# A change to a kernel

A Trainium2 kernel in raw Bass. Each change is traced through the code before it is run; then its result is given, and at the end why.

## The inputs

From the reference program:

~~~python
D_MODEL = 1024
BATCH = 1
SEQ = 256
DEPTH = 2
HEAD_DIM = 64
ROT_DIM = HEAD_DIM // 4
ROPE_THETA = 500000.0
NORM_EPS = 1e-6
NEG_INF = -1e30
Q_BLOCK = 128
NSA_HEADS = 8
NSA_GROUPS = 2
NSA_HPG = NSA_HEADS // NSA_GROUPS
CMP_LEN = 32
CMP_STRIDE = 16
CMP_HIDDEN = 256
SLC_LEN = 64
SLC_TOPN = 8
WINDOW = 256
SB_HEADS = 8
GLA_HEADS = 4
GLA_DK = 64
GLA_DV = 128
GLA_RANK = 16
GLA_TAU = 16.0
GLA_CHUNK = 64
FOX_HEADS = 8
BRANCH_WIDTH = 512
N_BRANCH = 4
D_FF = 4 * D_MODEL
NSA_QW = NSA_HEADS * HEAD_DIM
NSA_KVW = NSA_GROUPS * HEAD_DIM
SB_W = SB_HEADS * HEAD_DIM
FOX_W = FOX_HEADS * HEAD_DIM
SPLITS = (NSA_QW, NSA_KVW, NSA_KVW, NSA_KVW, NSA_KVW, NSA_KVW, NSA_KVW, NSA_HEADS * 3,
          SB_W, SB_W, SB_W,
          GLA_HEADS * GLA_DK, GLA_HEADS * GLA_DK, GLA_HEADS * GLA_DV, GLA_RANK, GLA_HEADS * GLA_DV,
          FOX_W, FOX_W, FOX_W, FOX_HEADS,
          N_BRANCH * D_MODEL)
D_IN = sum(SPLITS)
GRID_W = 64
CTX_LEN = 256
N_MIXERS = 2
GQA_HEADS = 16
def setup_inputs(seed=0):
    out = dict(first_inputs(seed))
    for name, value in second_inputs(seed + 1).items():
        if name != "x":
            out[name + "_2"] = value
    return out
def setup_inputs(seed=0):
    import zlib
    import numpy as np
    out = dict(_drawn_inputs(seed))
    spreads = {}
    factors = {'b_gate': 8.0,
     'nsa_cmp_pos_k': 8.0,
     'nsa_cmp_pos_v': 2.741,
     'gla_b_alpha': 3.336,
     'gla_norm': 6.631,
     'fox_b_f': 2.712,
     'norm_final': 2.959,
     'ctx_2': 3.538,
     'gqa_q_norm_2': 8.0,
     'gqa_k_norm_2': 8.0,
     'mla_q_norm_2': 8.0,
     'mla_kv_norm_2': 8.0}
    for name, (base, spread) in spreads.items():
        noise = np.random.default_rng([zlib.crc32(name.encode()), seed]).standard_normal(out[name].shape)
        drawn = base * np.exp(spread * noise) if base else spread * noise
        out[name] = jnp.asarray(drawn.astype(out[name].dtype))
    for name, factor in factors.items():
        out[name] = (out[name] * factor).astype(out[name].dtype)
    return out
~~~

## The kernel

This version passes the check below. Parts that the changes do not touch are left out, as marked.

~~~python
from contextlib import ExitStack
import numpy as np
import concourse.bass as bass
from concourse import mybir
F32, BF16, I32, U16 = mybir.dt.float32, mybir.dt.bfloat16, mybir.dt.int32, mybir.dt.uint16
F32R = mybir.dt.float32r
ACT = mybir.ActivationFunctionType
ALU = mybir.AluOpType
AX = mybir.AxisListType
P = 128
D, S, DEPTH = 1024, 256, 2
KD = D // P
TT = S // P
HD = 64
# ... lines 15 to 25 left out
HEADS, KV_HEADS = 16, 4
# ... lines 27 to 38 left out
SLOT = 528 * KD
N_SLOTS = 4
SPLIT_HALF = 2 * D
# ... lines 42 to 62 left out
    seen = np.stack([end[None, :] <= (tt * P + i)[:, None] for tt in range(TT)], 1).reshape(P, -1)
# ... lines 64 to 98 left out
    at, parts, n = {}, [], 0
    for name, a in tables.items():
        at[name] = (n, a.shape[1])
# ... lines 102 to 109 left out
        self.full = sem(label + "_full")
# ... lines 111 to 113 left out
    def claim(self, pe, name):
        i = self.order[name]
        assert i == self.filled, (name, i, self.filled)
        self.filled += 1
        if i >= self.n:
            pe.wait_ge(self.free_sems[i % self.n], i // self.n)
        return self.bank(name)
    def arrived(self, eng, name):
        eng.wait_ge(self.full, self.order[name] + 1)
        return self.bank(name)
    def taken(self, eng, *names):
        for name in names:
            i = self.order[name]
            eng.wait_ge(self.free_sems[i % self.n], i // self.n + 1)
    def free(self, name):
        return self.free_sems[self.order[name] % self.n]
class Weights:
    def __init__(self, sem, label, ring, slots, tiles, before={}):
        self.tiles, self.ring, self.slots, self.before = tiles, ring, slots, before
        self.order = {tile[0]: i for i, tile in enumerate(tiles)}
        self.loaded = [sem(f"{label}_loaded{s}") for s in range(N_SLOTS)]
        count, self.ready, held, self.last = [0] * N_SLOTS, [], {}, []
        for i, (_, _, _, sources, _) in enumerate(tiles):
            count[slots[i]] += 16 * len(sources)
            self.ready.append(count[slots[i]])
            self.last.append(held.get(slots[i]))
            held[slots[i]] = i
    def slot(self, i):
        _, k, n, _, _ = self.tiles[i]
        return self.ring[:, self.slots[i], 0:k * n].rearrange("p (k n) -> p k n", k=k)
    def load(self, sp, first=0, stop=None):
        for i, (name, _, _, sources, _) in list(enumerate(self.tiles))[first:stop]:
            if self.last[i] is not None:
                sp.wait_ge(*self.tiles[self.last[i]][4])
            if name in self.before:
                sp.wait_ge(*self.before[name])
            for part, src in sources:
                sp.dma_start(self.slot(i)[part], src).then_inc(self.loaded[self.slots[i]], 16)
    def arrived(self, pe, name):
        i = self.order[name]
        pe.wait_ge(self.loaded[self.slots[i]], self.ready[i])
        return self.slot(i)
class Split:
    def __init__(self, sem, label, weights, ring_low, buffers, parts, freed):
        self.weights, self.ring_low, self.buffers, self.freed, self.parts = weights, ring_low, buffers, freed, parts
        self.order = {part[0:2]: i for i, part in enumerate(parts)}
        self.high_made, self.cut = sem(label + "_high_made"), sem(label + "_cut")
    def part(self, i, low):
        name, _, axis, start, size = self.parts[i]
        at = self.weights.order[name]
        _, k, n, _, _ = self.weights.tiles[at]
        slot = self.weights.slots[at]
        slot = self.ring_low[slot][:, 0:k * n] if low else self.weights.ring[:, slot, 0:k * n]
        tile = slot.rearrange("p (k n) -> p k n", k=k)
        return tile[:, start:start + size, :] if axis == "k" else tile[:, :, start:start + size]
    def high(self, i):
        _, k, n = self.part(i, True).shape
        return self.buffers[i % len(self.buffers)][:, 0:k * n].rearrange("p (k n) -> p k n", k=k)
    def round_high(self, nc, pool, i):
        self.weights.arrived(pool, self.parts[i][0])
        if i >= len(self.buffers):
            pool.wait_ge(*self.freed[i - len(self.buffers)])
        nc.gpsimd.tensor_copy(self.high(i), self.part(i, False)).then_inc(self.high_made, 1)
    def make_low(self, nc, dve, *which):
        for i in which:
            if i < len(self.parts):
                dve.wait_ge(self.high_made, i + 1)
                nc.vector.tensor_tensor(self.part(i, True), self.part(i, False), self.high(i).bitcast(F32), ALU.subtract)\
                    .then_inc(self.cut, 1)
    def arrived(self, pe, name, which):
        i = self.order[name, which]
        pe.wait_ge(self.cut, i + 1)
        return self.high(i), self.part(i, True)
def product(nc, out, a, b, start, stop):
    nc.tensor.matmul(out, a[0], b[1], start=start, stop=False)
    nc.tensor.matmul(out, a[1], b[0], start=False, stop=False)
    return nc.tensor.matmul(out, a[0], b[0], start=False, stop=stop)
class Chain:
    def __init__(self, eng, sem):
        self.eng, self.sem, self.n = eng, sem, 0
# ... lines 194 to 198 left out
    def __init__(self, whole, at=0):
        self.whole, self.at = whole, at
    def take(self, *dims):
        n = int(np.prod(dims))
        part = self.whole[:, self.at:self.at + n]
        self.at += -(-n // 8) * 8
        assert self.at <= self.whole.shape[1], ("SBUF work space", self.at)
        if len(dims) == 1:
            return part
        names = "abcde"[:len(dims)]
        spec = f"p ({' '.join(names)}) -> p {' '.join(names)}"
        return part.rearrange(spec, **{c: d for c, d in zip(names, dims)})
def first_layer(nc, l, T, dram, out, sem, chip):
# ... lines 212 to 216 left out
    hT = work.take(KD, S)
# ... lines 218 to 244 left out
    yT = work.take(4 * 4, S)
# ... lines 246 to 268 left out
    rounded = chip["rounded"]
# ... lines 270 to 274 left out
    hT_low = rounded("hT_low", after_hT - KD * S, KD, S)
# ... lines 276 to 287 left out
    ident, one, eps = K("ident"), K("one"), K("eps")
# ... lines 289 to 296 left out
    NJ = len(jobs)
    PAIRS = NJ // 2
# ... lines 299 to 327 left out
    PROJ = Banks(sem, "proj", chip["psum"][0:2], proj_uses)
# ... lines 329 to 332 left out
    OT = Banks(sem, "out", chip["psum"][6:8],
               ["go0", "go1"] + [f"o_{k}{c}" for c in range(HALF_HEADS) for k in ("nsa", "fox", "sb")]
               + ["down2", "down3"])
    def done(name):
        return PROJ.full, PROJ.order[name] + 1
# ... lines 338 to 345 left out
        for at, n in enumerate(BRANCHES):
# ... lines 347 to 366 left out
    tiles = [*q_tiles, cmp_tile, in_tile("kwg", KS0 + 256, 280, "vwg"), in_tile("kvs", KS0, 256, "vs"),
# ... lines 368 to 388 left out
    W = Weights(sem, "w", chip["ring"], slots, tiles, {"up1": done("wo11")})
# ... lines 390 to 404 left out
    Y = Split(sem, "in", W, chip["ring_low"], chip["ring_high"], parts, freed)
    halves = [(f"up{i}", b, "n", 2 * P * b, 2 * P) for i in range(8) for b in range(2)]
    halves += [(f"down{i}", b, "k", 2 * b, 2) for i in range(8) for b in range(2)]
    X = Split(sem, "ff", W, chip["ring_low"], early_high + late_high, halves,
# ... lines 409 to 444 left out
    with nc.Block() as block:
        @block.sync
        def _(sp):
# ... lines 448 to 459 left out
            sp.wait_ge(*done("xT3"))
            sp.dma_start(wk1_sb, wk1).then_inc(wk1_in, 16)
            W.load(sp, 3, back_at)
            sp.wait_ge(*done("g31"))
# ... lines 464 to 467 left out
        def _(pe):
            def mm(out, lhsT, rhs, start, stop):
                return nc.tensor.matmul(out, lhsT, rhs, start=start, stop=stop)
# ... lines 471 to 473 left out
            def gemm_T(out, w, cols):
                for k in range(KD):
                    last = product(nc, out, [part[:, k, cols] for part in w], [part[:, k, :] for part in mixer_x],
                                   k == 0, k == KD - 1)
                return last
# ... lines 479 to 525 left out
            gemm_T(ps[:, 0:S], w, slice(0, P)).then_inc(PROJ.full, 1)
# ... lines 527 to 558 left out
            gemm_T(PROJ.claim(pe, "ga")[0:GLA_RANK, 0:S], Y.arrived(pe, "glag", 0), slice(0, GLA_RANK)).then_inc(PROJ.full, 1)
# ... lines 560 to 647 left out
            for t in range(TT):
# ... lines 649 to 654 left out
                last.then_inc(OT.full, 1)
# ... lines 656 to 711 left out
            def output(m):
# ... lines 713 to 732 left out
                if last_of:
                    last.then_inc(OT.full, 1)
# ... lines 735 to 743 left out
            def filler(i):
                w = Y.arrived(pe, f"gate{i // 4}", i % 4 // 2 * 256)
                ps = PROJ.claim(pe, f"g{i}")
                gemm_T(ps[:, 0:S], w, slice(i % 2 * P, i % 2 * P + P)).then_inc(PROJ.full, 1)
# ... lines 748 to 822 left out
            for i in range(8):
                for b in range(2):
                    w = X.arrived(pe, f"down{i}", b)
                    pe.wait_ge(hidden_ready, 2 * i + b + 1)
                    for k in range(2):
                        c = 4 * i + 2 * b + k
                        for t in range(TT):
                            for h in range(2):
                                last = product(nc, downs[2 * t + h][:, :], [part[:, c, t * P:(t + 1) * P] for part in (hidden_high, hidden_low)],
                                               [part[:, k, 512 * h:512 * h + 512] for part in w], c == 0, c == FFK - 1)
                                if c == FFK - 1:
                                    last.then_inc((SC, OT)[t].full, 1)
# ... lines 835 to 837 left out
        def _(act):
# ... lines 839 to 843 left out
            def take(name, out, in_=slice(None), **kw):
                ps = PROJ.arrived(act, name)
                copy(out, ps[:, in_], **kw).then_inc(PROJ.free(name), 1)
            def row_scale(ready):
# ... lines 848 to 851 left out
                f(rstd, stat, ACT.Sqrt, scale=1.0 / D, bias=eps).then_inc(rstd_ready, 1)
# ... lines 853 to 948 left out
            def filler(i):
# ... lines 950 to 952 left out
                if i in (2, 3):
# ... lines 954 to 957 left out
                    copy(yT[:, 8:12, t * P:(t + 1) * P], src, scale=cols[:, ROW_GLN:ROW_GLN + 1]).then_inc(PROJ.free(f"gyT{t}"), 1)
# ... lines 959 to 992 left out
            def output(m):
                kind, c, _ = jobs[2 * m]
                if kind != "slc":
# ... lines 996 to 999 left out
                    copy(yT[:, at + c, :], ps[:, 0:S]).then_inc(OT.free(f"o_{group}{c}"), 1)
# ... lines 1001 to 1017 left out
            copy(sb_high[:, :, :], yT[:, 4:8, :]).then_inc(y_rounded, 1)
# ... lines 1019 to 1036 left out
        def _(pool):
            for i in range(len(parts)):
                Y.round_high(nc, pool, i)
            pool.wait_ge(*done(f"br{BRANCHES[-1]}_{KD // 2 - 1}"))
            for i in range(2):
                X.round_high(nc, pool, i)
            pool.wait_ge(*done("wo11"))
# ... lines 1044 to 1046 left out
        def _(dve):
# ... lines 1048 to 1130 left out
            def prepare(n):
# ... lines 1132 to 1135 left out
                vec.tensor_tensor(d.rearrange("p (n j) -> p n j", j=2 * h), b,
                                  b[:, :, h - 1:h].to_broadcast([P, 512 // (2 * h), 2 * h]), ALU.subtract).then_inc(lv_diff, 1)
# ... lines 1138 to 1158 left out
            def cmp_scores(g):
# ... lines 1160 to 1165 left out
                vec.tensor_tensor(pc, pc, st.unsqueeze(3).to_broadcast([P, 4, TT, N_CMP]), ALU.subtract).then_inc(cmp_in, 1)
# ... lines 1167 to 1198 left out
            vec.scalar_tensor_tensor(log_f, fox_t, 0.0, log_f, ALU.min, ALU.subtract).then_inc(fox_ready, 1)
# ... lines 1200 to 1202 left out
            for t in range(TT):
# ... lines 1204 to 1209 left out
                last.then_inc(OT.free(f"go{t}"), 1)
# ... lines 1211 to 1233 left out
            def cut_y(n, c):
# ... lines 1235 to 1242 left out
                vec.tensor_tensor(y_low[:, part, :], yT[:, part, :], high.bitcast(F32), ALU.subtract).then_inc(y_cut, 1)
# ... lines 1244 to 1254 left out
            def cut_mixed(fc):
                part = slice(2 * fc, 2 * fc + 2)
                dve.wait_ge(mixed_rounded, fc + 1)
                vec.scalar_tensor_tensor(mixed_low[:, part, :], mixedT[:, part, :], 0.5, mixed_high[:, part, :].bitcast(F32),
                                         ALU.mult, ALU.subtract).then_inc(mixed_cut, 1)
            def add_out(h):
                for t in range(TT):
                    ps = PROJ.arrived(dve, f"wo{h}{t}")
                    part = x[:, t, 512 * h:512 * h + 512]
                    vec.tensor_tensor(part, part, ps[:, :], ALU.add).then_inc(PROJ.free(f"wo{h}{t}"), 1)
# ... lines 1265 to 1317 left out
    angle, turns, part = work.take(S), work.take(S), work.take(S)
# ... lines 1319 to 1387 left out
def second_block(nc, T, dram, out, sem, chip):
    x, consts, mod, cols2 = chip["x"], chip["consts"], chip["mod"], chip["cols2"]
    work = Carver(chip["work"])
    xc = work.take(TT, D)
    hT = work.take(KD, 2 * S)
    gate_rows = work.take(2, D)
    ln_rows = work.take(2, D)
# ... lines 1395 to 1400 left out
    late = work.at
    gate_src = z.rearrange("p a b -> p (a b)").rearrange("p (k j) -> p k j", k=KD)
    grid_swap, grid_cos, grid_sin = grid[:, 0:P], grid[:, P:P + S], grid[:, P + S:P + 2 * S]
    g = Carver(chip["work"], late)
# ... lines 1405 to 1408 left out
    g_turn = g.take(4, 6, S)
    g_yT = g.take(KD, 2 * S)
# ... lines 1411 to 1418 stand in the diff
    m_v = m.take(4, HEADS * HD)
    m_cq, m_ckv = m.take(3, S), m.take(2, 2 * S)
    early, spare = Carver(hT.rearrange("p a b -> p (a b)")), Carver(chip["work"], m.at - 7 * S)
# ... lines 1422 to 1426 left out
    m_sqkv = flat_xc[:, 0:4 * S].rearrange("p (c s) -> p c s", c=2)
    m_sqq = m_qT[:, 0:3, :]
# ... lines 1429 to 1435 stand in the diff
    hidden = Carver(chip["work"], at).take(KD, 2 * S)
    hidden_low, hidden_high = rounded("hidden_low2", at, KD, 2 * S), rounded("hidden_high2", at + KD * 2 * S, KD, 2 * S)
# ... lines 1438 to 1441 left out
        at = ((i * MOD_PARTS + part) * KD + k) * 2 + s
        return mod[:, at:at + 1]
    NT = [4, 2]
    UNITS = [3, 2]
    LAG = [3, 2]
    PAIRS = HEADS // 2
# ... lines 1448 to 1450 left out
    SPLIT_TILE = (0, NT[0] - 1)
# ... lines 1452 to 1456 left out
    for i in range(DEPTH):
        streams = NT[i] // TT
        if i == 0:
            proj += [f"{i}xT{t}{h}" for t in XT_ORDER[i] for h in range(2)]
            proj += ["0v0"] + gate_fills(0, "ga", 0) + ["0v1"] + gate_fills(0, "ga", 1)
# ... lines 1462 to 1464 left out
        else:
            proj += [f"1xT{t}{h}" for t in range(TT) for h in range(2)] + ["1cq0"] + gate_fills(1, "ga", 0) + ["1cq1"]
            proj += [f"1xT{t}{h}" for t in range(TT, 2 * TT) for h in range(2)] + ["1ckv0", "1ckv1", "1kpe"]
# ... lines 1468 to 1470 left out
        units = [(2 * c, u) for c in range(PAIRS) for u in range(UNITS[i])]
# ... lines 1472 to 1474 left out
        outs += [f"{i}o{c}" for c in range(PAIRS)] + [f"{i}wo{t}{h}" for t in range(NT[i]) for h in range(2)]
        proj += [f"{i}hT{t}{h}" for t in range(NT[i]) for h in range(2) if (i, t) != SPLIT_TILE]
        score += [f"{i}hT{t}{h}" for t in range(NT[i]) for h in range(2) if (i, t) == SPLIT_TILE]
        for q in range(QUARTERS):
# ... lines 1479 to 1484 left out
            outs += [f"{i}down{q}0{t}" for t in range(2, NT[i])]
            turned += [f"{i}down{q}1{t}" for t in range(2)]
            proj += [f"{i}down{q}1{t}" for t in range(2, NT[i])]
    PROJ = Banks(sem, "proj2", chip["psum"][0:2], proj)
    SC = Banks(sem, "score2", chip["psum"][2:4], score)
    PT = Banks(sem, "turn2", chip["psum"][4:6], turned)
    OT = Banks(sem, "out2", chip["psum"][6:8], outs)
    SCORE = (SC, PROJ)
    def down_banks(h, t):
        return ((SC, OT), (PT, PROJ))[h][t // 2]
# ... lines 1495 to 1498 left out
    def done(bank, name):
        return bank.full, bank.order[name] + 1
    def up_done(i, q, j, b):
        return done(PROJ, f"{i}up{q}_{(4 * j + 2 * b + 1) // UP_PER[i]}")
# ... lines 1503 to 1508 left out
    tiles = [("0kv", KD, kvw, [(whole, w_qkv[:, :, qw:qw + kvw])], done(PROJ, "0a1"))]
    tiles += [(f"0q{j}", KD, 512, [(whole, w_qkv[:, :, 512 * j:512 * j + 512])], done(PROJ, f"0a{4 * j + 5}"))
              for j in range(2)]
    for i in range(DEPTH):
        if i == 1:
            tiles += [("1cq", KD, Q_RANK, [(whole, w_in[:, :, 0:Q_RANK])], done(PROJ, "1cq1")),
                      ("1ckv", KD, KV_RANK + PE_DIM, [(whole, w_in[:, :, Q_RANK:])], done(PROJ, "1kpe")),
                      ("1ukv", 4, HEADS * HD, [((slice(None), 2 * e + k, slice(None)), w_ukv[k, e])
                                               for e in range(2) for k in range(2)], done(PROJ, "1v7"))]
            tiles += [(f"1uq{j}", 3, uq_half, [(whole, w_uq[:, :, uq_half * j:uq_half * (j + 1)])],
                       done(PROJ, f"1qf{4 * j + 3}")) for j in range(2)]
        w_o = chunked(dram[("gqa_w_o_2", "mla_w_o_2")[i]][0])
        w1, w2 = chunked(dram["mlp_w1_2"][i]), chunked(dram["mlp_w2_2"][i])
        last = NT[i] - 1
        tiles += [(f"{i}wo{h}", KD, 512, [(whole, w_o[:, :, 512 * h:512 * h + 512])], done(OT, f"{i}wo{last}{h}"))
                  for h in range(2)]
        for q in range(QUARTERS):
            for j in range(2):
                at = (2 * q + j) * 512
                tiles.append((f"{i}up{q}{j}", KD, 512, [(whole, w1[:, :, at:at + 512])], up_done(i, q, j, 1)))
                halves += [(f"{i}up{q}{j}", b, "n", 2 * P * b, 2 * P) for b in range(2)]
                freed += [up_done(i, q, j, b) for b in range(2)]
            for h in range(2):
                tiles.append((f"{i}down{q}{h}", KD, 512, [(whole, w2[:, KD * q:KD * q + KD, 512 * h:512 * h + 512])],
# ... lines 1533 to 1539 stand in the diff
    grid_in = sem("grid_in")
    ln_in = sem("ln_in")
    out_in = sem("out_done")
# ... lines 1543 to 1549 left out
    k_copied = sem("k_copied")
    max_ready = sem("max_ready2")
    prob_ready = sem("prob_ready2")
# ... lines 1553 to 1559 stand in the diff
    kpe_zero = sem("kpe_zero")
    act_self, dve_self = sem("act_self2"), sem("dve_self2")
    ln_order = [(i, j, t) for i in range(DEPTH) for j in range(2) for t in range(NT[i])]
    ln_count = {key: n + 1 for n, key in enumerate(ln_order)}
    gate_order = [(i, kind, s) for i in range(DEPTH) for kind in ("ga", "gm") for s in range(NT[i] // TT)]
# ... lines 1565 to 1567 left out
    cut_base = [0, NT[0]]
# ... lines 1569 to 1572 left out
    def buffers(i):
        return ((g_prob, g_turn, g_yT, 2 * S), (m_prob, m_turn, m_yT, S))[i]
# ... lines 1575 to 1581 left out
    with nc.Block() as block:
        @block.sync
        def _(sp):
            sp.dma_start(xc, dram["ctx_2"].rearrange("b (t p) d -> p (b t) d", p=P)).then_inc(ctx_in, 16)
            W.load(sp, 0, 1)
# ... lines 1587 to 1589 left out
            W.load(sp, 1)
# ... lines 1591 to 1595 left out
        def _(pe):
            def mm(o, lhsT, rhs, start, stop):
                return nc.tensor.matmul(o, lhsT, rhs, start=start, stop=stop)
# ... lines 1599 to 1604 left out
                        last = turn(ps[:, k * P:k * P + P], tok[t][:, (4 * h + k) * P:(4 * h + k + 1) * P])
                    last.then_inc(banks.full, 1)
            def turn_tiles(i, which):
# ... lines 1608 to 1614 stand in the diff
                    ps = PROJ.claim(pe, name)
                    for k in range(4):
                        last = turn(ps[:, k * P:k * P + P], gate_src[:, 4 * h + k, :])
                    last.then_inc(PROJ.full, 1)
            def gemm_T(o, w, cols, n=2 * S, chunks=KD, src=None):
                src = hT if src is None else src
                for k in range(chunks):
# ... lines 1622 to 1645 stand in the diff
                            .then_inc(SC.full, 1)
                    if n >= 2:
# ... lines 1648 to 1650 left out
            def mla_project():
                w = W.arrived(pe, "1cq")
                for j in range(2):
                    ps = PROJ.claim(pe, f"1cq{j}")
                    for b in range(2 - j):
                        c = 2 * j + b
                        last = gemm_T(ps[:, b * S:b * S + S], w, slice(c * P, c * P + P), S)
# ... lines 1658 to 1661 left out
                w = W.arrived(pe, "1ckv")
                for j in range(2):
                    gemm_T(PROJ.claim(pe, f"1ckv{j}")[:, :], w, slice(j * P, j * P + P)).then_inc(PROJ.full, 1)
                gemm_T(PROJ.claim(pe, "1kpe")[HD:MLA_QK, :], w, slice(KV_RANK, KV_RANK + PE_DIM)).then_inc(PROJ.full, 1)
# ... lines 1666 to 1680 left out
                w = W.arrived(pe, "1ukv")
                pe.wait_ge(normed, NORMED + 1)
                for j in range(8):
                    gemm_T(PROJ.claim(pe, f"1kn{j}")[:, :], w[:, 0:2], slice(j * P, j * P + P), chunks=2, src=m_ckv)\
# ... lines 1685 to 1705 left out
            def operands(i, h):
                if i == 0:
                    rows, kv = slice(h % 2 * HD, h % 2 * HD + HD), h // (HEADS // KV_HEADS)
                    return g_qT[rows, h // 2, :], g_kT[rows, kv, :], g_v[:, :, kv * HD:kv * HD + HD]
                return m_qT[0:MLA_QK, h, :], m_kT[0:MLA_QK, h, :], m_v[:, :, h * HD:h * HD + HD]
            def attention(i):
                prob, turned_p = buffers(i)[0:2]
                U = UNITS[i]
                for n in range(PAIRS * U + LAG[i] + 1):
                    if n < PAIRS * U:
# ... lines 1716 to 1729 left out
                    if LAG[i] <= n < PAIRS * U + LAG[i]:
# ... lines 1731 to 1739 left out
                    if n > LAG[i] and (n - LAG[i]) % U == 0:
                        c = (n - LAG[i]) // U - 1
                        PT.taken(pe, *[f"{i}t{h}_{u}" for u in range(U) for h in (2 * c, 2 * c + 1)])
                        ps = OT.claim(pe, f"{i}o{c}")
# ... lines 1744 to 1749 left out
                        last.then_inc(OT.full, 1)
            for i in range(DEPTH):
                yT, n_tok = buffers(i)[2:]
                turn_tiles(i, XT_ORDER[i] if i == 0 else XT_ORDER[i][0:TT])
                if i == 0:
                    gqa_project()
                    pe.wait_ge(k_copied, 8)
                else:
                    mla_project()
# ... lines 1759 to 1771 stand in the diff
                        turn_tile([f"{i}hT{t - 1}{h}" for h in range(2)], t - 1)
                per = UP_PER[i]
                src = [part[:, :, 0:n_tok] for part in (hT_high, hT_low)]
                def up_part(ps, n, cols):
                    w = X.arrived(pe, f"{i}up0{n // 4}", n // 2 % 2)
                    rows = slice(n % 2 * P, n % 2 * P + P)
                    for k in range(KD):
                        last = product(nc, ps[:, cols], [part[:, k, rows] for part in w],
# ... lines 1780 to 1782 left out
                if split:
                    pe.wait_ge(hT_cut, cut_base[i] + NT[i] - 1)
# ... lines 1785 to 1790 left out
                    turn_tile([f"{i}hT{t}{h}" for h in range(2)], t, SC)
                pe.wait_ge(hT_cut, cut_base[i] + NT[i])
                for q in range(QUARTERS):
                    for n in range(KD // per):
# ... lines 1795 to 1798 left out
                        for b in range(per):
# ... lines 1800 to 1802 left out
                            for k in range(KD):
                                last = product(nc, ps[:, b * n_tok:(b + 1) * n_tok], [part[:, k, cols] for part in w],
                                               [part[:, k, :] for part in src], k == 0, k == KD - 1)
                        last.then_inc(PROJ.full, 1)
                        for s in range(NT[i] // TT):
                            if q == 0 and n == GM_AT[s]:
                                turn_gate(i, "gm", s)
                    for h in range(2):
                        order = [(b, t) for b in range(2) for t in range(NT[i])]
# ... lines 1812 to 1826 left out
        def _(act):
# ... lines 1828 to 1831 left out
            def modulate(i, name, t, part, high=None, banks=PROJ):
                ps = banks.arrived(act, name)
                for k in range(4):
                    if high is not None:
                        f(high[:, k, t * P:t * P + P], ps[:, k * P:k * P + P], ACT.Identity,
                          scale=mod_col(i, part + 1, k, t // TT), bias=mod_col(i, part, k, t // TT))
                    last = f(hT[:, k, t * P:t * P + P], ps[:, k * P:k * P + P], ACT.Identity,
                             scale=mod_col(i, part + 1, k, t // TT), bias=mod_col(i, part, k, t // TT))
                last.then_inc(banks.free(name), 1)
# ... lines 1841 to 1893 left out
            def attention(i):
                prob, turned_p, yT = buffers(i)[0:3]
                U = UNITS[i]
                for n in range(PAIRS * U + LAG[i] + 1):
                    if n < PAIRS * U:
# ... lines 1899 to 1909 left out
                    if LAG[i] <= n < PAIRS * U + LAG[i]:
# ... lines 1911 to 1920 left out
                    if n > LAG[i] and (n - LAG[i]) % U == 0:
                        c = (n - LAG[i]) // U - 1
                        ps = OT.arrived(act, f"{i}o{c}")
                        copy(yT[:, c, :], ps[:, 0:yT.shape[2]]).then_inc(OT.free(f"{i}o{c}"), 1)
# ... lines 1925 to 1927 left out
            act.dma_start(nf_row, dram["norm_final"].partition_broadcast(P)).then_inc(gain_in, 16)
            for t in range(TT):
                link(f(nf_junk, x[:, t, :], ACT.Square, accum_out=nf_stat[:, t:t + 1]))
            f(nf_stat, nf_stat, ACT.Sqrt, scale=1.0 / D, bias=eps).then_inc(nf_scale, 1)
            act.wait_ge(mod_ready, 1)
# ... lines 1933 to 1939 stand in the diff
                attention(i)
                for t in range(NT[i] + 1):
                    if t < NT[i]:
                        ln_rstd(i, 0, t)
                    if t >= 1:
                        modulate(i, f"{i}hT{t - 1}0", t - 1, 3, hT_high, SC if (i, t - 1) == SPLIT_TILE else PROJ)
                per = UP_PER[i]
                for q in range(QUARTERS):
                    for n in range(KD // per):
# ... lines 1949 to 1955 left out
                        for s in range(NT[i] // TT):
                            if q == 0 and n == GM_AT[s]:
                                take_gate(i, "gm", s)
                for t in range(NT[i] - 1 if i == 0 else NT[i]):
                    ln_rstd(i, 1, t)
        @block.vector
        def _(dve):
# ... lines 1963 to 1973 left out
            def modulate(i, name, t, part, high=None, banks=PROJ):
                ps = banks.arrived(dve, name)
                for k in range(4):
                    if high is not None:
                        vec.tensor_scalar(high[:, 4 + k, t * P:t * P + P], ps[:, k * P:k * P + P],
                                          mod_col(i, part + 1, 4 + k, t // TT), mod_col(i, part, 4 + k, t // TT),
                                          ALU.mult, ALU.add)
                    last = vec.tensor_scalar(hT[:, 4 + k, t * P:t * P + P], ps[:, k * P:k * P + P],
                                             mod_col(i, part + 1, 4 + k, t // TT), mod_col(i, part, 4 + k, t // TT),
                                             ALU.mult, ALU.add)
                last.then_inc(banks.free(name), 1)
# ... lines 1985 to 1990 left out
            def layer_norm(i, j, t):
# ... lines 1992 to 1998 left out
                link(vec.scalar_tensor_tensor(xt, xt, ln_mv[:, t, 0:1], ln_rows[:, 0, :], ALU.subtract, ALU.mult))
# ... lines 2000 to 2008 left out
            def gqa_project():
                dve.wait_ge(first_in, 3 * 16)
                for n in range(NORMED + 1):
# ... lines 2012 to 2016 left out
                    if n >= 1:
                        raw = g_k[:, n - 1] if n < 3 else g_qT[:, n - 3]
                        dve.wait_ge(normed, n)
                        if n >= 2:
# ... lines 2021 to 2026 stand in the diff
                dve.wait_ge(rs_ready, NORMED + 1)
                for c in range(2):
# ... lines 2029 to 2054 left out
            def attention(i):
                prob, U = buffers(i)[0], UNITS[i]
                order = [(2 * c + e, u) for c in range(PAIRS) for u in range(U) for e in range(2)]
                for n in range(len(order) + 1):
# ... lines 2059 to 2068 left out
                    if n >= 1:
# ... lines 2070 to 2073 left out
                        link(vec.reciprocal(total[:, slot, 0:tiles_of], total[:, slot, 0:tiles_of]))
                        for t in range(tiles_of):
                            part = slice(0, 512) if u < 2 else slice(t * S, t * S + S)
# ... lines 2077 to 2082 stand in the diff
            scales = mod[:, :].rearrange("p (l m n) -> p l m n", l=2 * DEPTH, m=3)[:, :, 1, :]
            vec.tensor_scalar_add(scales, scales, 1.0).then_inc(mod_ready, 1)
            dve.wait_ge(mod_ready, 1)
# ... lines 2086 to 2090 left out
            for t in range(TT):
                vec.scalar_tensor_tensor(x[:, t, :], x[:, t, :], nf_stat[:, t:t + 1], nf_row, ALU.mult, ALU.mult)\
                    .then_inc(x_first, 1)
            for i in range(DEPTH):
                n_tok = buffers(i)[3]
                if i == 1:
                    widen(1, "ga", 0)
# ... lines 2098 to 2113 stand in the diff
                    if t < NT[i]:
                        for h in range(2):
                            residual(t, h, OT, f"{i}wo{t}{h}")
                        layer_norm(i, 0, t)
                    if t >= 1:
                        banks = SC if (i, t - 1) == SPLIT_TILE else PROJ
                        modulate(i, f"{i}hT{t - 1}1", t - 1, 3, hT_high, banks)
                        banks.taken(dve, f"{i}hT{t - 1}0", f"{i}hT{t - 1}1")
# ... lines 2122 to 2127 stand in the diff
                    for n in range(KD // per):
                        dve.wait_ge(hidden_squared, up_base[i] + (q * KD) // per + n + 1)
                        part = slice(n * per, (n + 1) * per)
                        vec.tensor_tensor(hidden_low[:, part, 0:n_tok], hidden[:, part, 0:n_tok],
                                          hidden_high[:, part, 0:n_tok].bitcast(F32), ALU.subtract).then_inc(hidden_ready, 1)
                        if q == 0 and n == GM_AT[0] and NT[i] > TT:
                            widen(i, "gm", 1)
                        if (n + 1) * per % 2 == 0:
                            make(8 * q + (n + 1) * per // 2 + 2)
                    if q == 0:
                        PROJ.taken(dve, *gate_fills(i, "gm", NT[i] // TT - 1))
                    for h in range(2):
                        make(8 * q + 4 + 2 * h + 3)
                        for t in range(NT[i]):
                            residual(t, h, down_banks(h, t), f"{i}down{q}{h}{t}", ALPHA if q == 0 else 1.0)
                            if q == QUARTERS - 1 and h == 1 and (i, t) != (0, NT[0] - 1):
                                layer_norm(i, 1, t)
# ... lines 2145 to 2150 stand in the diff
                    for half in range(2):
                        nc.gpsimd.tensor_copy(g_kT[half * HD:half * HD + HD, 2 * n + a, :], g_k[a * HD:a * HD + HD, n, :])\
                            .then_inc(k_copied, 1)
# ... lines 2154 to 2160 left out
            def highs(i, first, stop):
                if first == 0:
# ... lines 2163 to 2169 stand in the diff
            pool.wait_ge(kpe_ready, 1)
            for n in range(4):
                nc.gpsimd.tensor_copy(m_kT[HD:MLA_QK, 4 * n:4 * n + 4, :],
                                      m_kpe[HD:MLA_QK, :].unsqueeze(1).to_broadcast([PE_DIM, 4, 2 * S])).then_inc(k_copied, 1)
            highs(1, 0, 3)
            norm_rows(1, 1, ln_count[1, 0, NT[1] - 1])
            highs(1, 3, own)
def build(nc, T, dram, out):
    with ExitStack() as ctx:
# ... lines 2179 to 2181 left out
        def sem(name):
            names.append(name)
            return ctx.enter_context(nc.semaphore(f"{name}_{len(names)}"))
        n_f32 = dram["f32_tables"].shape[1]
        n_bf16 = dram["bf16_tables"].shape[1]
        chip = {"consts": sb("consts", [P, n_f32]), "masks": sb("masks", [P, n_bf16], BF16),
                }
        at = nc.sbuf_base
        chip["ring"] = sb("ring", [P, N_SLOTS, SLOT])
        chip["ring_low"] = [nc.alloc_sbuf_tensor_at(f"ring_low{n}", [P, SLOT], F32R, offset=at + 4 * n * SLOT)
# ... lines 2192 to 2197 stand in the diff
        cos, sin = sb("cos", [P, S]), sb("sin", [P, S])
        chip.update(x=x[:, :, :], cos=cos[:, :], sin=sin[:, :])
# ... lines 2200 to 2204 left out
        def rounded(name, at, *dims):
            n = int(np.prod(dims))
            assert at + n <= WORK, (name, at, n)
            return nc.alloc_sbuf_tensor_at(name, [P, *dims], F32R, offset=work_base + 4 * at)
        chip["rounded"] = rounded
        chip["psum"] = [ctx.enter_context(nc.psum_tensor(f"bank{i}", [P, 512], F32)) for i in range(8)]
# ... lines 2211 to 2227 left out
def kernel(**inputs):
# ... lines 2229 to 2240 left out
    for name, a in arrays.items():
        dram[name] = nc.dram_tensor(name, a.shape, mybir.dt.from_np(a.dtype), kind="ExternalInput").ap()
    out = nc.dram_tensor("out", (1, S, D), F32, kind="ExternalOutput").ap()
# ... lines 2244 to 2246 left out
~~~

## The check

Each version is built for the chip and then run in the instruction-level simulator with its race detector on. The run must end, and the outputs must be finite and agree with the reference within bounds. A version can fail by a data race, a semaphore race, a deadlock, NaN or inf, wrong values, a read of memory that it has not written, or a refusal by the build. The simulator fills memory that was never written with NaN and refuses most reads of bytes that still belong to an earlier tile.

## Change 1, to the kernel above

~~~diff
--- before.py
+++ after.py
@@ -1411,8 +1411,8 @@
     before = Carver(g_turn.rearrange("p a b c -> p (a b c)"))
     g_sq, g_rs, g_rot = before.take(2, 512), before.take(2, 512), before.take(S)
     g_prob = hT.rearrange("p k s -> p (k s)").rearrange("p (a b) -> p a b", a=8)
+    nf_row, nf_junk = before.take(D), before.take(D)
     g_turn = [g_turn[:, n] for n in range(4)]
-    nf_row, nf_junk = (g_yT.rearrange("p a b -> p (a b)")[:, n * D:(n + 1) * D] for n in range(2))
     m = Carver(chip["work"], late)
     m_kT = m.take(HEADS, 2 * S)
     m_qT = m.take(HEADS, S)
@@ -1429,7 +1429,10 @@
     m_rskv, m_rsq = z[:, 0], z[:, 1, 0:S]
     m_kpe, m_rot = gate_rows[:, 1, 0:512], gate_rows[:, 1, 512:1024]
     rounded = chip["rounded"]
-    half_high = [rounded(f"half_high{n}", late + n * SPLIT_HALF, SPLIT_HALF) for n in range(3)]
+    half_high = [rounded(f"half_high{n}", late + n * SPLIT_HALF, SPLIT_HALF) for n in (2, 0, 1)]
+    turn_high = [rounded(f"turn_high{n}", late + (5 + n) * SPLIT_HALF, SPLIT_HALF) for n in range(2)]
+    h_high = rounded("h_high", late + 7 * SPLIT_HALF, KD, 2 * S)
+    gy_high, gy_low = rounded("gy_high", late, KD, 2 * S), rounded("gy_low", late + 7 * SPLIT_HALF, KD, 2 * S)
     at = late + 3 * SPLIT_HALF
     hT_low, hT_high = rounded("hT_low2", TT * D, KD, 2 * S), rounded("hT_high2", at, KD, 2 * S)
     at += KD * 2 * S
@@ -1533,7 +1536,14 @@
                               done(down_banks(h, last), f"{i}down{q}{h}{last}")))
                 halves += [(f"{i}down{q}{h}", b, "k", 4 * b, 4) for b in range(2)]
                 freed += [(down_used, 8 * i + 2 * q + h + 1), done(down_banks(h, last), f"{i}down{q}{h}{last}")]
-    W = Weights(sem, "w2", chip["ring"], [n % N_SLOTS for n in range(len(tiles))], tiles)
+    W = Weights(sem, "w2", chip["ring"], [n % N_SLOTS for n in range(len(tiles))], tiles,
+                {"0wo0": done(PROJ, "0a9"), "0up01": done(OT, f"0wo{NT[0] - 1}1")})
+    qkv_parts = [("0kv", 256, "n", 256, 256), ("0kv", 0, "n", 0, 256)]
+    qkv_parts += [(f"0q{j}", 256 * b, "n", 256 * b, 256) for j in range(2) for b in range(2)]
+    Q = Split(sem, "qkv", W, chip["ring_low"], chip["ring_high"], qkv_parts,
+              [done(PROJ, name) for name in ("0v1", "0a1", "0a3", "0a5", "0a7", "0a9")])
+    O = Split(sem, "wo", W, chip["ring_low"], chip["ring_mid"] + turn_high,
+              [(f"0wo{h}", 4 * b, "k", 4 * b, 4) for h in range(2) for b in range(2)], [])
     X = Split(sem, "mlp", W, chip["ring_low"], half_high, halves, freed)
     ctx_in, gain_in = sem("ctx_in"), sem("gain_in")
     first_in = sem("first_in")
@@ -1553,7 +1563,8 @@
     var_ready = sem("var_ready")
     ln_scale = sem("ln_scale")
     x_ready = sem("x_ready")
-    hT_cut = sem("hT_cut2")
+    hT_cut, h_cut = sem("hT_cut2"), sem("h_cut")
+    gy_rounded, gy_cut = sem("gy_rounded"), sem("gy_cut")
     hidden_squared = sem("hidden_squared2")
     hidden_ready = sem("hidden_ready2")
     kpe_ready = sem("kpe_ready")
@@ -1608,7 +1619,8 @@
                 for t in which:
                     x_arrived(pe, i, t)
                     turn_tile([f"{i}xT{t}{h}" for h in range(2)], t)
-                PROJ.taken(pe, *[f"{i}xT{t}{h}" for t in which for h in range(2)])
+                if i == 1:
+                    PROJ.taken(pe, *[f"{i}xT{t}{h}" for t in which for h in range(2)])
             def turn_gate(i, kind, s):
                 pe.wait_ge(gate_wide, gate_count[i, kind, s])
                 for h, name in enumerate(gate_fills(i, kind, s)):
@@ -1622,24 +1634,29 @@
                     last = mm(o, w[:, k, cols], src[:, k, 0:n], k == 0, k == chunks - 1)
                 return last
             def gqa_project():
-                w = W.arrived(pe, "0kv")
+                w = Q.arrived(pe, "0kv", 256)
                 pe.wait_ge(first_in, 3 * 16)
                 kw = KV_HEADS * HD
+                source = (h_high, hT_low)
                 for j in range(2):
                     ps = PROJ.claim(pe, f"0v{j}")
                     for b in range(2):
+                        t = 2 * j + b
+                        pe.wait_ge(h_cut, t + 1)
                         for k in range(KD):
-                            t = 2 * j + b
-                            last = mm(ps[:, b * kw:(b + 1) * kw], hT[:, k, t * P:t * P + P], w[:, k, kw:2 * kw],
-                                      k == 0, k == KD - 1)
+                            last = product(nc, ps[:, b * kw:(b + 1) * kw], [part[:, k, t * P:t * P + P] for part in source],
+                                           [part[:, k, :] for part in w], k == 0, k == KD - 1)
                     last.then_inc(PROJ.full, 1)
                     turn_gate(0, "ga", j)
                 for n in range(NORMED + 2):
                     if n < NORMED:
-                        if n >= 2 and n % 4 == 2:
-                            w = W.arrived(pe, f"0q{n // 4}")
-                        c = n if n < 2 else (n - 2) % 4
-                        gemm_T(PROJ.claim(pe, f"0a{n}")[:, :], w, slice(c * P, c * P + P)).then_inc(PROJ.full, 1)
+                        if n % 2 == 0:
+                            w = Q.arrived(pe, "0kv", 0) if n == 0 else Q.arrived(pe, f"0q{(n - 2) // 4}", (n - 2) % 4 // 2 * 256)
+                        ps = PROJ.claim(pe, f"0a{n}")
+                        for k in range(KD):
+                            last = product(nc, ps[:, :], [part[:, k, n % 2 * P:n % 2 * P + P] for part in w],
+                                           [part[:, k, :] for part in source], k == 0, k == KD - 1)
+                        last.then_inc(PROJ.full, 1)
                     if 1 <= n <= NORMED:
                         PROJ.taken(pe, f"0a{n - 1}")
                         mm(SC.claim(pe, f"0ms{n - 1}")[:, :], K("head_mean"), g_sq[:, (n - 1) % 2], True, True)\
@@ -1759,13 +1776,21 @@
                     pe.wait_ge(k_copied, 12)
                 attention(i)
                 OT.taken(pe, f"{i}o{PAIRS - 2}", f"{i}o{PAIRS - 1}")
-                w = [W.arrived(pe, f"{i}wo{h}") for h in range(2)]
+                if i == 0:
+                    pe.wait_ge(gy_cut, PAIRS)
+                else:
+                    w = [W.arrived(pe, f"{i}wo{h}") for h in range(2)]
                 for t in range(NT[i] + 1):
                     if t < NT[i]:
                         for h in range(2):
                             ps = OT.claim(pe, f"{i}wo{t}{h}")
                             for c in range(KD):
-                                last = mm(ps[:, :], yT[:, c, t * P:t * P + P], w[h][:, c, :], c == 0, c == KD - 1)
+                                if i == 0:
+                                    wh = O.arrived(pe, f"0wo{h}", c // 4 * 4)
+                                    last = product(nc, ps[:, :], [part[:, c, t * P:t * P + P] for part in (gy_high, gy_low)],
+                                                   [part[:, c % 4, :] for part in wh], c == 0, c == KD - 1)
+                                else:
+                                    last = mm(ps[:, :], yT[:, c, t * P:t * P + P], w[h][:, c, :], c == 0, c == KD - 1)
                             last.then_inc(OT.full, 1)
                     if t >= 1 and (i, t - 1) != SPLIT_TILE:
                         pe.wait_ge(x_ready, ln_count[i, 0, t - 1])
@@ -1933,7 +1958,7 @@
             for i in range(DEPTH):
                 n_tok = buffers(i)[3]
                 for t in XT_ORDER[i] if i == 0 else XT_ORDER[i][0:TT]:
-                    modulate(i, f"{i}xT{t}0", t, 0)
+                    modulate(i, f"{i}xT{t}0", t, 0, h_high if i == 0 else None)
                 if i == 1:
                     ln_rstd(0, 1, NT[0] - 1)
                 (gqa_project, mla_project)[i]()
@@ -2021,6 +2046,8 @@
                             dve.wait_ge(roped, n - 1)
                         rotate(raw[:, 0:S], f"0rt{n - 1}", None, grid_sin, grid_cos, g_rot, lambda ps: ps[:, 0:S])\
                             .then_inc(roped, 1)
+                    if n in (1, 3, 5):
+                        Q.make_low(nc, dve, 3 + n // 2)
             def mla_project():
                 vec.memset(m_kpe[0:HD, :], 0.0).then_inc(kpe_zero, 1)
                 pe_rows = slice(HD, MLA_QK)
@@ -2077,6 +2104,8 @@
                             last = vec.tensor_scalar(prob[:, slot, part], prob[:, slot, part], total[:, slot, t:t + 1],
                                                      None, ALU.mult)
                         last.then_inc(prob_ready, 1)
+                    if i == 0 and n in (30, 38):
+                        O.make_low(nc, dve, (n - 30) // 8)
             every = mod[:, :].rearrange("p (n s) -> p n s", s=2)
             link(vec.tensor_tensor(every, every, cols2[:, ROW_ADA:ROW_ADA + DEPTH * MODC].unsqueeze(2)
                                    .to_broadcast([P, DEPTH * MODC, 2]), ALU.add))
@@ -2098,16 +2127,26 @@
                 for t in XT_ORDER[i]:
                     if i == 1 and t == TT:
                         layer_norm(0, 1, NT[0] - 1)
-                    modulate(i, f"{i}xT{t}1", t, 0)
+                    modulate(i, f"{i}xT{t}1", t, 0, h_high if i == 0 else None)
+                    if i == 0:
+                        PROJ.taken(dve, f"{i}xT{t}0", f"{i}xT{t}1")
+                        part = slice(t * P, (t + 1) * P)
+                        vec.tensor_tensor(hT_low[:, :, part], hT[:, :, part], h_high[:, :, part].bitcast(F32), ALU.subtract)\
+                            .then_inc(h_cut, 1)
+                        if t == 1:
+                            Q.make_low(nc, dve, 0)
                 if i == 0:
                     widen(0, "ga", 1)
+                    Q.make_low(nc, dve, 1, 2)
                 (gqa_project, mla_project)[i]()
                 attention(i)
                 own = len(halves) // DEPTH
                 def make(n):
                     if n < own:
                         X.make_low(nc, dve, own * i + n)
-                for n in range(3):
+                if i == 0:
+                    O.make_low(nc, dve, 2, 3)
+                for n in range(1 if i == 0 else 3):
                     make(n)
                 PROJ.taken(dve, *gate_fills(i, "ga", NT[i] // TT - 1))
                 for t in range(NT[i] + 1):
@@ -2122,6 +2161,9 @@
                         part = slice((t - 1) * P, t * P)
                         vec.tensor_tensor(hT_low[:, :, part], hT[:, :, part], hT_high[:, :, part].bitcast(F32), ALU.subtract)\
                             .then_inc(hT_cut, 1)
+                if i == 0:
+                    make(1)
+                    make(2)
                 widen(i, "gm", 0)
                 per = UP_PER[i]
                 for q in range(QUARTERS):
@@ -2145,6 +2187,9 @@
                         make(8 * q + 5 + 2 * h + 3)
         @block.gpsimd
         def _(pool):
+            for n in range(len(qkv_parts)):
+                Q.round_high(nc, pool, n)
+            pool.wait_ge(Q.high_made, len(qkv_parts))
             for n in range(2):
                 pool.wait_ge(roped, n + 1)
                 for a in range(2):
@@ -2163,7 +2208,21 @@
                     pool.wait_ge(*done(OT, f"{i}o{PAIRS - 1}"))
                 for n in range(first, stop):
                     X.round_high(nc, pool, own * i + n)
-            highs(0, 0, 3)
+            pool.wait_ge(k_copied, 8)
+            pool.wait_ge(*done(PROJ, "0a9"))
+            for n in range(2):
+                O.round_high(nc, pool, n)
+            for c in range(PAIRS):
+                OT.taken(pool, f"0o{c}")
+                nc.gpsimd.tensor_copy(gy_high[:, c, :], g_yT[:, c, :]).then_inc(gy_rounded, 1)
+                pool.wait_ge(gy_rounded, c + 1)
+                nc.gpsimd.tensor_tensor(gy_low[:, c, :], g_yT[:, c, :], gy_high[:, c, :].bitcast(F32), ALU.subtract)\
+                    .then_inc(gy_cut, 1)
+            for n in range(2, 4):
+                O.round_high(nc, pool, n)
+            highs(0, 0, 1)
+            pool.wait_ge(*done(OT, f"0wo{NT[0] - 1}1"))
+            highs(0, 1, 3)
             norm_rows(0, 1, ln_count[0, 0, NT[0] - 1])
             highs(0, 3, own)
             norm_rows(1, 0, ln_count[0, 1, NT[0] - 1])
@@ -2192,6 +2251,8 @@
                             for n in range(N_SLOTS)]
         chip["ring_high"] = [nc.alloc_sbuf_tensor_at(f"ring_high{n}", [P, SLOT // 2], F32R,
                                                      offset=at + 4 * (N_SLOTS - 1) * SLOT + 2 * n * SLOT) for n in range(2)]
+        chip["ring_mid"] = [nc.alloc_sbuf_tensor_at(f"ring_mid{n}", [P, SLOT // 2], F32R,
+                                                    offset=at + 4 * (N_SLOTS - 2) * SLOT + 2 * n * SLOT) for n in range(2)]
         at = nc.sbuf_base
         x = sb("x_sb", [P, TT, D])
         chip["hT_high"] = nc.alloc_sbuf_tensor_at("hT_high", [P, KD, S], F32R, offset=at)
~~~

### Trace

1. The hunks in order.
- `nf_row, nf_junk` move from `g_yT` into the `before` carver over `g_turn`.
- `half_high` is reordered to (2, 0, 1); `turn_high`, `h_high`, `gy_high`, `gy_low` are new F32R views of the work area.
- `W` gains two `before` waits. `Q` splits the layer 0 QKV weights, `O` splits `0wo`.
- Semaphores `h_cut`, `gy_rounded`, `gy_cut` are added, plus two per Split.
- PE: the `PROJ.taken` after `turn_tiles` is kept only for layer 1; `gqa_project` and layer 0's output projection use `product`.
- ACT and DVE: layer 0 `modulate` also writes `h_high`; DVE cuts `hT_low` and calls `Q.make_low` and `O.make_low`; `make(1)`, `make(2)` move behind the residual loop.
- Pool: six Q roundings first, later the O roundings and the `gy` split; the first `highs` call is divided.
- `ring_mid` is a view of ring slot 2.

2. Addresses, in floats from `late`. `half_high` lies at 4096, 0, 2048 for buffers 0, 1, 2. `hT_high2` is 6144..10240, `hidden` 10240..14336, `hidden_high2` 14336..18432. So `turn_high` is 10240..14336, `h_high` and `gy_low` are 14336..18432, and `gy_high` is 0..4096. The lines placing `g_qT`, `g_kT`, `g_k`, `g_v` are left out. Their uses give 8 x 512, 4 x 512, 2 x 512 and 4 x 256 floats, 8192 in all. Then `g_turn` is 8192..14336 and `g_yT` is 14336..18432, exactly `h_high`. The `before` carver uses 1024 + 1024 + 256 + 2048 = 4352 of 6144. No view passes the end already held by `hidden_high2`.

3. Is `nf_row` overwritten early? It sits above `g_rot`, apart from `g_sq` and `g_rs`. `g_turn` is written only in attention, from transposes of probabilities that DVE released after reading `nf_row`. Closed by `last.then_inc(prob_ready, 1)`, later on the same DVE queue; the Trainium skill's PSUM page calls VectorE a strict FIFO.

4. `h_high`/`hT_low`. ACT writes chunks 0..3, DVE 4..7, and each frees its bank. DVE waits on both with `PROJ.taken(dve, f"{i}xT{t}0", f"{i}xT{t}1")`, then cuts in place over `hT`, since `hT_low2` starts at `TT * D`, where `hT` starts. PE waits `h_cut, t + 1`.
 Question: does this count name tile t if `XT_ORDER[0]`, left out, is not 0, 1, 2, 3? For 2, 3, 0, 1 the count 1 would mean tile 2. But PE first passes `Q.arrived(pe, "0kv", 256)`, needing `Q.cut` 1, which DVE makes only at `t == 1`. In that order tile 1 is last, behind all four cuts. In natural order the counts are exact. Both plausible orders close. All `0a` fills follow `0v1`, which waited for 4.

5. Q weights. Tile slots are kv 0, q0 1, q1 2, wo0 3, wo1 0, up00 1, up01 2, down00 3. `ring_low` starts at the ring's base, so lows are in place. Highs take 8 x 256 = 2048 of 2112 floats in slot 3. Parts 0, 2, 4 share buffer 0; 1, 3, 5 share buffer 1. Reuse waits are part 2 on `0v1`, part 3 on `0a1`, part 4 on `0a3`, part 5 on `0a5`: each is the last reader. PE uses kv0 for n = 0, 1; q0 halves for 2..3 and 4..5; q1 halves for 6..7 and 8..9. Column `n % 2 * P` stays in 256. wo0 enters slot 3 only after `done(PROJ, "0a9")`.

6. Deadlock in projection?
- `make_low(0)` needs only the kv load and Pool's first rounding.
- `make_low(1, 2)` precedes DVE's `gqa_project` and needs `0v1`. PE reaches it through `ga` fills whose second bank needs `0v0` taken. The consumer of `0v0` is left out. DVE's printed routine opens with `first_in` and the norm loop, and no DVE line shown takes V; ACT is the natural reader, though unconfirmed.
- DVE n = 1 waits for `0a1`, then makes part 3; PE needs it only at n = 4. DVE n = 1's rotation may need PE n = 2, which uses part 2, already made.
- DVE n = 3 makes part 4 after `0a3`; PE needs it at n = 6.
- DVE n = 5 makes part 5 after `0a5`; PE needs it at n = 8.
 Pool delays the K copies past `0a5`, but PE waits for `k_copied` only after projection. The printed chain has no cycle.

7. SP order. kv, q0, q1 load before the `0a9` wait of wo0. Then wo1 waits for `0a1`, up00 for `0a5`, both already met. up01 waits for `0wo31`, whose inputs wo0 and wo1 precede it on SP. Nothing those matmuls need is behind up01.

8. O weights. Highs 0, 1 go to slot 2 after Pool's `wait_ge(*done(PROJ, "0a9"))`, the last use of q1; up01 replaces them after `0wo31`. Highs 2, 3 go to `turn_high` after the loop that waits for `0o7`, so `g_turn` is finished. Sizes 4 x 512 = 2048 fit. DVE makes lows 0, 1 at n = 30 and 38 of 0..48; Pool's two roundings need neither attention nor DVE's later work. Lows 2, 3 follow attention. Parts are indexed `c // 4 * 4` and `c % 4`, matching keys 0 and 4.

9. `gy` split. Pool waits for ACT's copy `o{c}`, copies `g_yT[:, c]` to `gy_high[:, c]`, waits on `gy_rounded` and subtracts in place. Question: does `gy_high` overwrite queries still needed? If `g_qT` is first in the carver, as the fitting sizes suggest, chunk c holds heads 2c and 2c + 1 only; `operands` reads `g_qT[rows, h // 2, :]`. Output c follows both heads' scores, probabilities and turns, so chunk c is dead. Later score reads use larger chunks. PE waits `gy_cut, PAIRS` = 8. All Pool operands are SBUF, legal under the Trainium skill's GPSIMD page; its warning about different cores is met by the explicit wait.

10. MLP startup. Buffer 0 is 4096..6144, apart from `gy_high`, and is written after `0o7`. Buffers 1, 2 cover `gy_high` and wait for `0wo31`. The suspicion is that PE's early up fills need part 1 before DVE's moved `make(1)`, which follows tile 3. `up_part` uses part 0 for n = 0, 1. The count of early fills is left out, but `up_done` puts them in PROJ, with two banks of 512 columns, and layer 0 has 512 tokens: `done` counts are per fill, and an incomplete fill cannot be freed before tile 3. So at most two banks, n = 0 and 1, can be open. `make(0)` suffices. Tile 3 uses SC. After it `make(1)`, `make(2)` proceed: up01 is released by `0wo31`, with no wait on them.

11. Later overlaps. `hidden` and `hidden_high2` are written from up fills, which PE issues after all `wo` matmuls; the Trainium skill's TensorE page states matmuls complete in program order. Thus `turn_high` and `gy_low` are dead. Layer 1's `half_high` order only permutes addresses inside `m_kT`, and its first rounding waits for `1o7`. The product omits only low times low, as the MLP does, so the values should stay close.

12. No fault follows from the printed lines. The riskiest access is `gy_high` over the query area during attention, closed by `OT.taken(pool, f"0o{c}")` if the hidden carver order is as sized. The remaining doubt is that order and the V consumer. The forecast is a pass.

Verdict before the run: it passes the check (chance of passing: 84 in 100).

### Result

The version passed the check. It also gave the right result on a Trainium2 chip.

## Why change 1 passed

A near version failed with a data race:

~~~text
RaceCondition: Serialization hazard (Pool instruction with Q7 core 4 writing SBUF partitions 64-79 then Pool instruction with Q7 core 0 writing SBUF partitions 64-79): the earlier instruction is Pool instruction #182 and engine Pool is only synchronized with Pool instructions through #180 when the current instruction issues; two Q7 cores both reading, or both writing, the same 16 SBUF partitions at the same time can corrupt data and hang the Pool engine (seen on trn2 hardware). Make the Pool engine wait for the earlier instruction's completion before it issues the current one.
Earlier instruction:
[cut]
~~~

From that version to this one:

~~~diff
--- before.py
+++ after.py
@@ -2190,4 +2190,5 @@
             for n in range(len(qkv_parts)):
                 Q.round_high(nc, pool, n)
+            pool.wait_ge(Q.high_made, len(qkv_parts))
             for n in range(2):
                 pool.wait_ge(roped, n + 1)
@@ -2208,4 +2209,5 @@
                 for n in range(first, stop):
                     X.round_high(nc, pool, own * i + n)
+            pool.wait_ge(k_copied, 8)
             pool.wait_ge(*done(PROJ, "0a9"))
             for n in range(2):
~~~

The fragile place is Pool's own queue. `Q.round_high` and `O.round_high` copy all 128 partitions from start 0, so core 4 serves partitions 64-79. The K copies into `g_kT[half * HD:half * HD + HD, 2 * n + a, :]` start at partition 64 when `half` is 1, so core 0 serves 64-79. The deciding rule comes from the message: two cores writing the same 16 partitions need a completion wait between the instructions. The GPSIMD page's warning that consecutive Pool instructions are no barrier between cores agrees.

The near version lacked that wait. Core 4 writing, then core 0 writing, fits a Q rounding (likely one of the last) followed by a `half` 1 copy; the message does not name the lines. `pool.wait_ge(Q.high_made, len(qkv_parts))` waits for all six roundings.

`pool.wait_ge(k_copied, 8)` covers the opposite order: 2 x 2 x 2 = 8 copies, then `O.round_high`. The `0a9` wait alone does not require those copies to be complete. No run of a version lacking only this second wait is shown.

Before the change, no Q rounding preceded the K copies, and `highs(0, 0, 3)` waited for `0o7`, behind PE's `pe.wait_ge(k_copied, 8)`.

The trace in hindsight. The forecast was right. The decisive risk was missed, however: step 1 omits both of these Pool waits, and step 9 applies the cross-core warning only to the `gy` pair, where both instructions start at partition 0. Step 12 therefore names `gy_high` over the queries as the riskiest access. Step 2 assumed the carver sizes, steps 9 and 12 its order, step 4 that `XT_ORDER[0]` is one of two orders, step 6 the `0v0` reader and DVE's `0a1` wait, and step 10 the early fills. The pass shows that none of these broke the check, without revealing the left-out lines.

To carry over. When full-height Pool copies are placed beside Pool copies starting at partition 64, map each operand's partitions to cores counted from its own start, and check for a completion wait at both the entry to and the exit from the offset copies.
